# Transformer block: dilated attention with relative bias, spatial gating and feed-forward

A Trainium2 kernel in Tile, and a series of changes to it. Each change is traced through the code, then its result is given.

The kernel runs one block over 256 tokens as a list of matmul steps; weights arrive by DMA in chunks of four row blocks through three raw buffers. Each piece is split into a float32r `hi` part and a `lo` remainder in slots handed out by tag, and `run_step` accumulates `hi` and `lo` products in one PSUM bank per output tile before an evacuation function takes over. Attention, spatial gating and parts of the layer-norm and residual work are attached to step numbers through `at` and run after the step, while the tags released through `at` are returned before it. The relative bias is a one-hot matmul whose rows go through a DRAM scratch `scr`, so that a skewed read gives `Bt` one distance per query and key; `mult` then weights the exponentials by how many patterns admit that distance. Semaphores and slot waits are derived automatically from the recorded accesses to each buffer.

## The inputs

The reference program's inputs, by name, type and shape:

~~~text
x: float32 [1, 256, 2048]
w_in: float32 [1, 2048, 9216]
rel_bias: float32 [32, 8]
ln_v_gain: float32 [1, 1024]
ln_v_bias: float32 [1, 1024]
w_spatial: float32 [1, 8, 128, 128]
b_spatial: float32 [1, 8, 128]
w_proj_a: float32 [1, 1024, 2048]
w_proj_b: float32 [1, 1024, 2048]
w_out: float32 [1, 2048, 2048]
ln1_gain: float32 [1, 2048]
ln1_bias: float32 [1, 2048]
w_ff1: float32 [1, 2048, 8192]
b_ff1: float32 [1, 8192]
w_ff2: float32 [1, 8192, 2048]
b_ff2: float32 [1, 2048]
ln2_gain: float32 [1, 2048]
ln2_bias: float32 [1, 2048]
~~~

## The kernel

This version passes the check below.

~~~python
import math
from contextlib import ExitStack
import numpy as np
import concourse.bass as bass
import concourse.tile as tile
from concourse import mybir
from concourse.masks import make_identity
from concourse._compat import with_exitstack
F32 = mybir.dt.float32
F32R = mybir.dt.float32r
I32 = mybir.dt.int32
AF = mybir.ActivationFunctionType
ALU = mybir.AluOpType
AX = mybir.AxisListType
P = 128
S = 256
NT = S // P
D = 2048
H = 8
DH = 128
DA = H * DH
G = 8
DB = G * 128
FF = 4 * D
CW = 512
KC = 4
KH = 2
NRAW = 3
RING = tuple(f"R{i}" for i in range(6))
LOOK = len(RING) - 1
NCT = CW // P
NBUCKET = 32
MAXDIST = 2048
ALPHA = 2.0 ** 0.25
EPS = 1e-5
NEG = -1e30
SCALE = DH ** -0.5
PATTERNS = ((128, 1), (512, 4), (2048, 16))
MAGIC = 0x5F3759DF
def shape_constants():
    m = np.arange(384)
    n = 255 - m
    nf = np.maximum(n, 1).astype(np.float32)
    ex = NBUCKET // 2
    large = ex + (np.log(nf / np.float32(ex)) / np.float32(math.log(MAXDIST / ex))
                  * np.float32(NBUCKET - ex)).astype(np.int32)
    bucket = np.where(n < ex, np.maximum(n, 0), np.minimum(large, NBUCKET - 1))
    def count(k):
        return sum(((k >= 0) & (k % d == 0) & (k <= w)).astype(np.float32) for w, d in PATTERNS)
    oh = np.zeros((P, 384), np.float32)
    oh[bucket, 383 - m] = 1.0
    oh[NBUCKET, 383 - m] = np.where(count(n) > 0, 0.0, NEG)
    mult = count(128 + np.arange(P)[:, None] - np.arange(256)[None, :])
    return oh, mult.astype(np.float32)
@with_exitstack
def block_kernel(ctx: ExitStack, tc: tile.TileContext, xT, x, w_in, rel_bias, lnv_g, lnv_b, wsT, b_sp,
                 w_pa, w_pb, w_out, ln1_g, ln1_b, ln1_gT, ln1_bT, w_ff1, b_ff1, w_ff2, b_ff2, ln2_g, ln2_b,
                 c_oh, c_mult, out):
    nc = tc.nc
    big = ctx.enter_context(tc.tile_pool(name="big", bufs=1))
    raws = ctx.enter_context(tc.tile_pool(name="raws", bufs=NRAW))
    work = ctx.enter_context(tc.tile_pool(name="work", bufs=2))
    small = ctx.enter_context(tc.tile_pool(name="small", bufs=2))
    dram = ctx.enter_context(tc.tile_pool(name="dram", bufs=1, space=bass.MemoryType.DRAM))
    ps = ctx.enter_context(tc.tile_pool(name="ps", bufs=6, space=bass.MemoryType.PSUM))
    psx = ctx.enter_context(tc.tile_pool(name="psx", bufs=2, space=bass.MemoryType.PSUM))
    ctx.enter_context(tc.manual_schedule())
    def f32(ap):
        return ap.bitcast(F32)
    def bcast(src, n, off=0):
        return bass.AP(tensor=src.tensor, offset=src.offset + off, ap=[[0, P], [1, n]])
    def hilo(hi, lo, src):
        nc.scalar.activation(hi, src, AF.Copy)
        nc.vector.tensor_tensor(lo, src, f32(hi), op=ALU.subtract)
    chunks, pieces, steps = [], [], []
    raw_t, load_with, split_with, load_post = {}, {}, {}, {}
    free = []
    state = dict(split=0)
    class Group:
        def __init__(self, src, col, nk, act, mode, evac, row=0, tags=(), sub=None, after=None):
            self.src, self.col, self.nk, self.act, self.mode, self.evac = src, col, nk, act, mode, evac
            self.row, self.tags, self.sub, self.after = row, tags, sub or nc.vector, after
            self.p = {}
    def add_pieces(g, sizes=None, cs=None):
        out = []
        for c in cs or range(g.nk // KC):
            r0 = g.row + c * KC * P
            chunks.append(g.src[r0:r0 + KC * P, g.col:g.col + CW].rearrange("(k p) n -> p k n", p=P))
            k0 = 0
            for n in (sizes or {}).get(c, (KH,) * (KC // KH)):
                out.append(len(pieces))
                pieces.append(dict(g=g, chunk=len(chunks) - 1, k0=k0, k=c * KC + k0, n=n, last=k0 + n == KC, uses=0))
                k0 += n
        return out
    def add_step(piece, part, first=False, last=False):
        pieces[piece]["uses"] += 1
        steps.append((piece, part, first, last))
        return len(steps) - 1
    def add_group(g, sizes=None):
        hs = add_pieces(g, sizes)
        for h in hs:
            add_step(h, "all", h == hs[0], h == hs[-1])
    def issue_load(j):
        if j >= len(chunks):
            return
        raw_t[j] = raws.tile([P, KC, CW], F32, name="raw")
        parts = [(h["k0"], h["n"]) for h in pieces if h["chunk"] == j] if j == 0 else [(0, KC)]
        for k0, n in parts:
            nc.sync.dma_start(raw_t[j][:, k0:k0 + n, :], chunks[j][:, k0:k0 + n, :])
            if j in load_with:
                load_with[j](k0, n)
    def emit_splits():
        while state["split"] < len(pieces):
            h = pieces[state["split"]]
            tags = h["g"].tags
            tag = next((t for t in free if t in tags), None) or next((t for t in free if t in RING), None)
            if tag is None:
                return
            free.remove(tag)
            if h["chunk"] in split_with:
                split_with[h["chunk"]](h["k0"], h["n"])
            n = h["n"]
            t = big.tile([P, 2, KH, CW], F32R, name="w2", tag=tag)
            h["tag"], h["hi"], h["lo"] = tag, t[:, 0, :n, :], t[:, 1, :n, :]
            sl = raw_t[h["chunk"]][:, h["k0"]:h["k0"] + n, :]
            if h["g"].sub is nc.gpsimd:
                nc.vector.tensor_copy(h["hi"], sl)
            else:
                nc.scalar.activation(h["hi"], sl, AF.Copy)
            h["g"].sub.tensor_tensor(h["lo"], sl, f32(h["hi"]), op=ALU.subtract)
            state["split"] += 1
            if h["last"]:
                issue_load(h["chunk"] + NRAW)
                for f in load_post.pop(h["chunk"], []):
                    f()
    def bank(g, i):
        if i not in g.p:
            g.p[i] = ps.tile([P, CW], F32, name="mm")
        return g.p[i]
    def run_step(s):
        piece, part, first, last = steps[s]
        h = pieces[piece]
        g, n, k0 = h["g"], h["n"], h["k"]
        hi, lo = h["hi"], h["lo"]
        if g.mode == "as":
            toks = range(NT) if part == "all" else [part]
            for i in toks:
                t, cs = (i[0], slice(i[1] * S, (i[1] + 1) * S)) if isinstance(i, tuple) else (i, slice(0, CW))
                p = bank(g, i)[:, cs]
                for kk in range(n):
                    av = g.act(k0 + kk)
                    ah, al = av[:, t * P:(t + 1) * P], av[:, S + t * P:S + (t + 1) * P]
                    nc.tensor.matmul(p, ah, hi[:, kk, cs], start=first and kk == 0, stop=False)
                    nc.tensor.matmul(p, ah, lo[:, kk, cs], start=False, stop=False)
                    nc.tensor.matmul(p, al, hi[:, kk, cs], start=False, stop=last and kk == n - 1)
        else:
            toks = {"lo01": (0, 1), "lo23": (2, 3)}.get(part, range(NCT))
            for ot in toks:
                p = bank(g, ot)
                ws_ = slice(ot * P, (ot + 1) * P)
                for kk in range(n):
                    av = g.act(k0 + kk)
                    st, en = first and kk == 0, last and kk == n - 1
                    if part == "all":
                        nc.tensor.matmul(p, hi[:, kk, ws_], av, start=st, stop=False)
                    if part in ("all", "lo01", "lo23"):
                        nc.tensor.matmul(p[:, :S], lo[:, kk, ws_], av[:, :S], start=False, stop=en)
                    if part in (0, 1):
                        ts = slice(part * P, (part + 1) * P)
                        nc.tensor.matmul(p.rearrange("p (a t) -> p a t", a=2)[:, :, ts], hi[:, kk, ws_],
                                         av.rearrange("p (a t) -> p a t", a=2)[:, :, ts], start=st, stop=False)
        h["uses"] -= 1
        if h["uses"] == 0:
            free.append(h["tag"])
        if last:
            for i in toks:
                g.evac(i, g.p.pop(i))
            if g.after and not g.p:
                g.after()
    later, rounds = [], []
    def halves(p, bias=None):
        t = work.tile([P, S], F32, name="half", tag="half", bufs=3)
        if bias is None:
            nc.scalar.activation(t, p[:, S:], AF.Copy)
        else:
            nc.scalar.activation(t, p[:, S:], AF.Identity, bias=bias)
        s = work.tile([P, S], F32, name="sum", tag="sum", bufs=7)
        nc.vector.tensor_tensor(s, p[:, :S], t, op=ALU.add)
        return s
    def quads(name, tags):
        return [big.tile([P, 4, 2 * S], F32R, name=f"{name}{i}", tag=t) for i, t in enumerate(tags)]
    xs = quads("xs", [f"S1{i}" for i in range(4)])
    qT = big.tile([P, H, S], F32, name="qT", tag="A0")
    kT = big.tile([P, H, S], F32, name="kT", tag="A1")
    vN = big.tile([P, NT, DA], F32, name="vN", tag="A2")
    Bt = big.tile([P, H, S], F32, name="Bt", tag="A3")
    attnT = quads("attnT", ["A4", "A5"])
    vb = big.tile([P, NT, DB], F32, name="vb", tag="S5")
    lnv = big.tile([P, 2, DB], F32, name="lnv", tag="S6")
    wb = big.tile([P, 2, G, P], F32, name="wb", tag="W")
    ws, bsp = wb[:, 0], wb[:, 1]
    mult = big.tile([P, S], F32, name="mult")
    ident = big.tile([P, P], F32, name="ident")
    bff1 = big.tile([P, FF // P], F32, name="bff1")
    gb1 = big.tile([P, 2, D // P], F32, name="gb1")
    tiles = {}
    def bias_rows():
        rb = work.tile([P, P], F32, name="rb", tag="pt")
        oh = work.tile([P, 384], F32, name="oh", tag="e")
        nc.gpsimd.memset(rb, 0.0)
        nc.gpsimd.memset(rb[NBUCKET:NBUCKET + 1, :H], 1.0)
        nc.sync.dma_start(rb[:NBUCKET, :H], rel_bias)
        nc.sync.dma_start(oh, c_oh)
        tiles["rb"], tiles["oh"] = rb, oh
    def bias_toeplitz():
        pr = psx.tile([P, CW], F32, name="aux")
        nc.tensor.matmul(pr[:, :384], tiles["rb"], tiles["oh"], start=True, stop=True)
        rows = work.tile([H, 384], F32, name="rows", tag="s")
        nc.scalar.activation(rows, pr[:H, :384], AF.Copy)
        scr = dram.tile([H, 384], F32, name="scr")
        nc.gpsimd.dma_start(scr, rows)
        base = scr[:, :]
        nc.gpsimd.dma_start(Bt, bass.AP(tensor=base.tensor, offset=base.offset + 1,
                                        ap=[[1, P], [384, H], [1, S]]))
    att = {}
    def attn_scores(h):
        p = psx.tile([P, CW], F32, name="aux")
        nc.tensor.matmul(p[:, :P], qT[:, h, :P], kT[:, h, :P], start=True, stop=True)
        nc.tensor.matmul(p[:, P:P + S], qT[:, h, P:], kT[:, h, :], start=True, stop=True)
        s = work.tile([P, P + S], F32, name="s", tag="s")
        ng = small.tile([P, NT], F32, name="ng")
        den = small.tile([P, NT], F32, name="den")
        for t, (sl, bt) in enumerate(((slice(0, P), Bt[:, h, P - 1::-1]), (slice(P, P + S), Bt[:, h, ::-1]))):
            nc.vector.scalar_tensor_tensor(s[:, sl], p[:, sl], SCALE, bt, op0=ALU.mult, op1=ALU.add)
            nc.vector.tensor_reduce(ng[:, t:t + 1], s[:, sl], axis=AX.X, op=ALU.max, negate=True)
        e = work.tile([P, P + S], F32, name="e", tag="e")
        for t, (sl, mu) in enumerate(((slice(0, P), mult[:, P:]), (slice(P, P + S), mult))):
            nc.scalar.activation(e[:, sl], s[:, sl], AF.Exp, bias=ng[:, t:t + 1])
            nc.vector.scalar_tensor_tensor(s[:, sl], e[:, sl], 1.0, mu, op0=ALU.mult, op1=ALU.mult,
                                           accum_out=den[:, t:t + 1])
        rec = small.tile([P, NT], F32, name="rec")
        nc.vector.reciprocal(rec, den)
        for t, sl in enumerate((slice(0, P), slice(P, P + S))):
            nc.vector.tensor_scalar(e[:, sl], s[:, sl], rec[:, t:t + 1], None, op0=ALU.mult)
        att[h] = e
    def attn_transpose(h):
        e = att[h]
        p = psx.tile([P, CW], F32, name="aux")
        for c in range(3):
            nc.tensor.transpose(p[:, c * P:(c + 1) * P], e[:, c * P:(c + 1) * P], ident)
        pt = work.tile([P, P + S], F32, name="pt", tag="pt")
        nc.scalar.activation(pt, p[:, :P + S], AF.Copy)
        att[h] = pt
    def attn_values(h):
        pt = att.pop(h)
        p = psx.tile([P, CW], F32, name="aux")
        nc.tensor.matmul(p[:, :S], vN[:, 0, h * DH:(h + 1) * DH], pt[:, :S], start=True, stop=False)
        nc.tensor.matmul(p[:, P:S], vN[:, 1, h * DH:(h + 1) * DH], pt[:, S:], start=False, stop=True)
        d = attnT[h // 4][:, h % 4, :]
        hilo(d[:, :S], d[:, S:], p[:, :S])
    def rsqrt(var, n):
        v = small.tile([P, n], F32, name="rv")
        hv = small.tile([P, n], F32, name="rh")
        y = small.tile([P, n], F32, name="ry")
        t = small.tile([P, n], F32, name="rt")
        nc.vector.tensor_scalar(v, var, EPS, None, op0=ALU.add)
        nc.vector.tensor_scalar(y.bitcast(I32), v.bitcast(I32), 1, None, op0=ALU.arith_shift_right)
        nc.vector.tensor_scalar(hv, v, -0.5, None, op0=ALU.mult)
        nc.vector.tensor_scalar(y.bitcast(I32), y.bitcast(I32), -1.0, float(MAGIC), op0=ALU.mult, op1=ALU.add)
        for _ in range(3):
            if n == 1:
                nc.vector.scalar_tensor_tensor(t, y, hv, y, op0=ALU.mult, op1=ALU.mult)
            else:
                nc.vector.tensor_tensor(t, y, y, op=ALU.mult)
                nc.vector.tensor_tensor(t, t, hv, op=ALU.mult)
            nc.vector.scalar_tensor_tensor(y, t, 1.5, y, op0=ALU.add, op1=ALU.mult)
        return y
    def ln_stats(t):
        mv = small.tile([P, 2], F32, name="mv", bufs=4)
        nc.vector.bn_aggr(mv, tiles["st"][:, t, :, :].rearrange("p a b -> p (a b)"))
        tiles["mv", t], tiles["r", t] = mv, rsqrt(mv[:, 1:2], 1)
    def ln_v_stats():
        st = tiles["vst"]
        mv = small.tile([P, NT, 2], F32, name="mvv")
        for t in range(NT):
            nc.vector.bn_aggr(mv[:, t, :], st[:, t, :, :].rearrange("p a b -> p (a b)"))
        tiles["vmv"], tiles["vr"] = mv, rsqrt(mv[:, :, 1], NT)
    def ln_v(t, c):
        mv, r = tiles["vmv"], tiles["vr"]
        sl = slice(c * CW, (c + 1) * CW)
        nc.vector.scalar_tensor_tensor(vb[:, t, sl], vb[:, t, sl], mv[:, t, 0:1], lnv[:, 0, sl],
                                       op0=ALU.subtract, op1=ALU.mult)
        nc.vector.scalar_tensor_tensor(vb[:, t, sl], vb[:, t, sl], r[:, t:t + 1], lnv[:, 1, sl],
                                       op0=ALU.mult, op1=ALU.add)
    def gmlp(g):
        uT = tiles["uT"]
        if g == 0:
            tiles["gmlpT"] = quads("gmlpT", ["S40", "S41"])
        p = psx.tile([P, CW], F32, name="aux")
        for c in range(NT):
            nc.tensor.matmul(p[:, c * P:(c + 1) * P], vb[:, c, g * P:(g + 1) * P], ws[:, g, :],
                             start=True, stop=True)
        z = work.tile([P, NT, P], F32, name="z", tag="half", bufs=3)
        nc.vector.tensor_tensor(z, p[:, :S].rearrange("p (c i) -> p c i", c=NT),
                                bsp[:, g:g + 1, :].to_broadcast([P, NT, P]), op=ALU.add)
        zz = work.tile([P, S], F32, name="zz", tag="sum", bufs=7)
        nc.vector.tensor_tensor(zz, z.rearrange("p c i -> p (c i)"), uT[:, g, :], op=ALU.mult)
        d = tiles["gmlpT"][g // 4][:, g % 4, :]
        rounds.append((hilo, d[:, :S], d[:, S:], zz))
    def ev_qk(dst, base):
        def ev(ot, p):
            t = work.tile([P, S], F32, name="half", tag="half", bufs=3)
            nc.scalar.activation(t, p[:, S:], AF.Copy)
            nc.vector.tensor_tensor(dst[:, base + ot, :], p[:, :S], t, op=ALU.add)
        return ev
    def ev_v(base):
        def ev(ot, p):
            nc.scalar.activation(vN[:, ot, base:base + CW], p, AF.Copy)
        return ev
    def ev_vb(c):
        def ev(ot, p):
            if c == 0 and ot == 0:
                tiles["vst"] = small.tile([P, NT, 2, 6], F32, name="vst", bufs=1)
            d = vb[:, ot, c * CW:(c + 1) * CW]
            nc.scalar.activation(d, p, AF.Gelu_apprx_tanh)
            nc.vector.bn_stats(tiles["vst"][:, ot, c, :], d)
        return ev
    def ev_u(base):
        def fin(ot, s):
            if base + ot == 0:
                tiles["uT"] = big.tile([P, G, S], F32, name="uT", tag="S6")
            nc.scalar.activation(tiles["uT"][:, base + ot, :], s, AF.Gelu_apprx_tanh)
        def ev(ot, p):
            later.append((fin, ot, halves(p)))
        return ev
    def ev_gate(w, g):
        def fin(ot, s):
            if w == 0 and ot == 0:
                tiles["G", g] = big.tile([P, 2, NCT, S], F32, name="gate", tag=f"A{g}")
            nc.scalar.activation(tiles["G", g][:, w, ot, :], s, AF.Sigmoid)
        def ev(ot, p):
            later.append((fin, ot, halves(p)))
        return ev
    def ev_ya(g):
        def fin(ot, s):
            gt = tiles["G", g]
            nc.vector.tensor_tensor(gt[:, 0, ot, :], gt[:, 0, ot, :], s, op=ALU.mult)
        def ev(ot, p):
            later.append((fin, ot, halves(p)))
        return ev
    def ev_yb(g):
        def fin(ot, s):
            if g == 0 and ot == 0:
                tiles["merged"] = quads("merged", [f"S1{i}" for i in range(4)])
            gt, d = tiles["G", g], tiles["merged"][g][:, ot, :]
            nc.vector.tensor_tensor(s, s, gt[:, 1, ot, :], op=ALU.mult)
            nc.vector.tensor_tensor(s, s, gt[:, 0, ot, :], op=ALU.add)
            rounds.append((hilo, d[:, :S], d[:, S:], s))
        def ev(ot, p):
            later.append((fin, ot, halves(p)))
        return ev
    def start_residual():
        for t in range(NT):
            tiles["y", t] = big.tile([P, D], F32, name="y", tag=f"S4{t}")
            nc.gpsimd.dma_start(tiles["y", t], x[t * P:(t + 1) * P, :])
        tiles["st"] = small.tile([P, NT, 4, 6], F32, name="st")
    def ev_out(c):
        def ev(t, p):
            y = tiles["y", t][:, c * CW:(c + 1) * CW]
            nc.vector.scalar_tensor_tensor(y, y, ALPHA, p, op0=ALU.mult, op1=ALU.add)
            nc.vector.bn_stats(tiles["st"][:, t, c, :], y)
            if c == 3:
                ln_stats(t)
                normalise(t, 0)
        return ev
    def normalise(t, c):
        z = tiles["y", t][:, c * CW:(c + 1) * CW]
        if c == 0:
            nc.vector.tensor_scalar(z, z, tiles["mv", t][:, 0:1], tiles["r", t], op0=ALU.subtract, op1=ALU.mult)
            neg = tiles["neg", t] = small.tile([P, 1], F32, name="neg")
            nc.vector.scalar_tensor_tensor(neg, tiles["mv", t][:, 0:1], -1.0, tiles["r", t], op0=ALU.mult, op1=ALU.mult)
        else:
            nc.scalar.activation(z, z, AF.Identity, bias=tiles["neg", t], scale=tiles["r", t])
    def ln1_part(t, c):
        if t == 0 and c == 0:
            tiles["hT"] = quads("hT", ["S5", "A4", "A5", "W"])
        p = psx.tile([P, CW], F32, name="aux")
        for kk in range(4):
            k = c * 4 + kk
            nc.tensor.transpose(p[:, kk * P:(kk + 1) * P], tiles["y", t][:, k * P:(k + 1) * P], ident)
        if c < 3:
            normalise(t, c + 1)
        for e in range(2):
            hf = work.tile([P, 2, P], F32, name="hf", tag="se"[e])
            for kk in range(2):
                k = c * 4 + 2 * e + kk
                src, gn, bn = p[:, (2 * e + kk) * P:(2 * e + kk + 1) * P], gb1[:, 0, k:k + 1], gb1[:, 1, k:k + 1]
                if e:
                    nc.vector.tensor_scalar(hf[:, kk, :], src, gn, bn, op0=ALU.mult, op1=ALU.add)
                else:
                    nc.scalar.activation(hf[:, kk, :], src, AF.Identity, bias=bn, scale=gn)
            d = tiles["hT"][c][:, 2 * e:2 * e + 2, :]
            hi, lo = d[:, :, t * P:(t + 1) * P], d[:, :, S + t * P:S + (t + 1) * P]
            if e:
                nc.vector.tensor_copy(hi, hf)
            else:
                nc.scalar.activation(hi, hf, AF.Copy)
            nc.vector.tensor_tensor(lo, hf, f32(hi), op=ALU.subtract)
    def load_wide(key, src, tag):
        tiles[key] = big.tile([P, D], F32, name="wide", tag=tag)
        nc.gpsimd.dma_start(tiles[key], bcast(src, D))
    def residual2(c, part):
        sl = slice(c * CW, (c + 1) * CW)
        bb = tiles["b_ff2"][:, sl]
        if part == 0:
            nc.vector.scalar_tensor_tensor(bb, tiles["ln1_b"][:, sl], ALPHA, bb, op0=ALU.mult, op1=ALU.add)
        else:
            y = tiles["y", part - 1][:, sl]
            nc.vector.scalar_tensor_tensor(y, y, ALPHA, tiles["ln1_g"][:, sl], op0=ALU.mult, op1=ALU.mult)
            nc.vector.tensor_tensor(y, y, bb, op=ALU.add)
    def ev_ff1(f):
        def fin(ot, s):
            if ot == 0:
                tiles["a", f] = big.tile([P, NCT, 2 * S], F32R, name="a", tag=f"A{f % 4}")
            a = tiles["a", f]
            q = work.tile([P, S], F32, name="sq", tag="sum", bufs=7)
            nc.vector.scalar_tensor_tensor(q, s, 0.0, s, op0=ALU.max, op1=ALU.mult)
            rounds.append((hilo, a[:, ot, :S], a[:, ot, S:], q))
        def ev(ot, p):
            k = f * NCT + ot
            later.append((fin, ot, halves(p, bff1[:, k:k + 1])))
        return ev
    NB = FF // 1024
    def ev_ff2(blk, c):
        def ev(i, p):
            t, half = i if isinstance(i, tuple) else (i, None)
            y = tiles["y", t][:, c * CW:(c + 1) * CW]
            if blk == NB - 1 and c == 0:
                tiles["st2", t] = small.tile([P, 8, 6], F32, name="st2")
            if half is None:
                nc.vector.tensor_tensor(y, y, p, op=ALU.add)
            else:
                ys = y[:, half * S:(half + 1) * S]
                nc.vector.tensor_tensor(ys, ys, p[:, half * S:(half + 1) * S], op=ALU.add)
            if blk == NB - 1:
                for e in range(2) if half is None else (half,):
                    nc.vector.bn_stats(tiles["st2", t][:, 2 * c + e, :], y[:, e * S:(e + 1) * S])
                if c == 3 and half in (None, 1):
                    ln2(t)
        return ev
    def ln2(t):
        gn, bn, y = tiles["ln2_g"], tiles["ln2_b"], tiles["y", t]
        cs = [slice(c * CW, (c + 1) * CW) for c in range(4)]
        mv = small.tile([P, 2], F32, name="mv", bufs=4)
        nc.vector.bn_aggr(mv, tiles["st2", t].rearrange("p a b -> p (a b)"))
        neg = small.tile([P, 1], F32, name="neg")
        nc.vector.tensor_scalar(neg, mv[:, 0:1], -1.0, None, op0=ALU.mult)
        for c in (3, 2):
            nc.scalar.activation(y[:, cs[c]], y[:, cs[c]], AF.Identity, bias=neg)
            nc.gpsimd.tensor_tensor(y[:, cs[c]], y[:, cs[c]], gn[:, cs[c]], op=ALU.mult)
        r = rsqrt(mv[:, 1:2], 1)
        nc.scalar.activation(y[:, cs[3]], y[:, cs[3]], AF.Copy, scale=r)
        nc.gpsimd.tensor_tensor(y[:, cs[3]], y[:, cs[3]], bn[:, cs[3]], op=ALU.add)
        rows = out[t * P:(t + 1) * P, :]
        nc.scalar.dma_start(rows[:, cs[3]], y[:, cs[3]])
        for c, parts in ((0, 1), (2, 1), (1, 2)):
            if c < 2:
                nc.vector.scalar_tensor_tensor(y[:, cs[c]], y[:, cs[c]], mv[:, 0:1], gn[:, cs[c]],
                                               op0=ALU.subtract, op1=ALU.mult)
            w = CW // parts
            for k in range(parts):
                sl = slice(c * CW + k * w, c * CW + (k + 1) * w)
                nc.vector.scalar_tensor_tensor(y[:, sl], y[:, sl], r, bn[:, sl], op0=ALU.mult, op1=ALU.add)
                nc.sync.dma_start(rows[:, sl], y[:, sl])
    def quad(key):
        return lambda k: tiles[key][k // 4][:, k % 4, :]
    tiles["xs"], tiles["attnT"] = xs, attnT
    actx = quad("xs")
    side = {}
    def at(s, f, *a):
        side.setdefault(s, []).append((f, a))
    o_q, o_k, o_v = 0, DA, 2 * DA
    o_u, o_vb, o_ga, o_gb = 3 * DA, 3 * DA + DB, 3 * DA + 2 * DB, 3 * DA + 2 * DB + D
    gs = [Group(w_in, o_v + i * CW, 16, actx, "as", ev_v(i * CW)) for i in range(2)]
    for c in range(4):
        for g in gs:
            hs = add_pieces(g, {0: (1,) * KC} if g is gs[0] else None, (c,))
            for h in hs:
                add_step(h, "all", c == 0 and h == hs[0], c == 3 and h == hs[-1])
    for i in range(2):
        add_group(Group(w_in, o_q + i * CW, 16, actx, "ws", ev_qk(qT, i * NCT)))
    for i in range(2):
        add_group(Group(w_in, o_k + i * CW, 16, actx, "ws", ev_qk(kT, i * NCT)))
    at(len(steps) - 10, bias_toeplitz)
    s_att = len(steps)
    for h in range(H):
        at(s_att + 1 + 2 * h, attn_scores, h)
        at(s_att + 4 + 2 * h, attn_transpose, h)
        at(s_att + 6 + 2 * h, attn_values, h)
    for i in range(2):
        add_group(Group(w_in, o_vb + i * CW, 16, actx, "as", ev_vb(i)))
    at(len(steps), ln_v_stats)
    for i in range(4):
        at(len(steps) + 1 + i, ln_v, i % 2, i // 2)
    for i in range(2):
        add_group(Group(w_in, o_u + i * CW, 16, actx, "ws", ev_u(i * NCT)))
    for g in range(G):
        at(len(steps) + 3 + 2 * g, gmlp, g)
    for i in range(4):
        add_group(Group(w_in, o_ga + i * CW, 16, actx, "ws", ev_gate(0, i)))
    for i in range(4):
        add_group(Group(w_in, o_gb + i * CW, 16, actx, "ws", ev_gate(1, i)))
    for i in range(4):
        add_group(Group(w_pa, i * CW, 8, quad("attnT"), "ws", ev_ya(i)))
        add_group(Group(w_pb, i * CW, 8, quad("gmlpT"), "ws", ev_yb(i), after=start_residual if i == 3 else None))
    for i in range(3):
        add_group(Group(w_out, i * CW, 16, quad("merged"), "as", ev_out(i)))
    spare = ("A0", "A1", "A2", "A3", "S6")
    wide = tuple(f"S1{i}" for i in range(4))
    at(len(steps), free.extend, spare)
    g = Group(w_out, 3 * CW, 16, quad("merged"), "as", ev_out(3), tags=spare)
    hs = add_pieces(g)
    for t in range(NT):
        for h in hs:
            s = add_step(h, t, h == hs[0], h == hs[-1])
        for c in range(4):
            at((s + 4 + c + (c == 3) if t == 0 else s + 5 + c), ln1_part, t, c)
    at(s + 9, free.extend, wide)
    g = Group(w_ff1, 0, 16, quad("hT"), "ws", ev_ff1(0), tags=spare, sub=nc.gpsimd)
    hs = add_pieces(g)
    for part in (0, 1, "lo01", "lo23"):
        for h in hs:
            s = add_step(h, part, part == 0 and h == hs[0], part not in (0, 1) and h == hs[-1])
    at(s + 1, load_wide, "ln2_b", ln2_b, "S6")
    def ff1(f):
        add_group(Group(w_ff1, f * CW, 16, quad("hT"), "ws", ev_ff1(f), tags=wide if f == 1 else ()))
    def ff2(blk, c):
        return Group(w_ff2, c * CW, 8, lambda k: tiles["a", 2 * blk + k // NCT][:, k % NCT, :], "as",
                     ev_ff2(blk, c), row=blk * 1024, tags=("A4", "A5", "W") if blk == NB - 1 else ())
    ff1(1)
    for key, src, tag in (("b_ff2", b_ff2, "S10"), ("ln1_b", ln1_b, "S11"), ("ln1_g", ln1_g, "S12"),
                          ("ln2_g", ln2_g, "S13")):
        at(len(steps) - 1, load_wide, key, src, tag)
    for i in range(4):
        for j in range(3):
            at(len(steps) + 4 + 3 * i + j, residual2, i, j)
    for b in range(1, NB):
        ff1(2 * b)
        ff1(2 * b + 1)
        if b == NB - 1:
            at(len(steps), free.extend, ("A4", "A5", "W"))
        for c in range(4):
            add_group(ff2(b - 1, c))
    for c in range(2):
        add_group(ff2(NB - 1, c))
    gs = [ff2(NB - 1, c) for c in range(2, 4)]
    hss = [add_pieces(g) for g in gs]
    for part, hs in ((0, hss[0]), (0, hss[1]), (1, hss[0]), ((1, 0), hss[1]), ((1, 1), hss[1])):
        for h in hs:
            add_step(h, part, h == hs[0], h == hs[-1])
    xr = xT.rearrange("(k p) s -> p k s", p=P)
    xraw = [big.tile([P, 8, S], F32, name="xraw", tag=f"S4{i}") for i in range(2)]
    def load_x(c):
        def f(k0, n):
            k = (c % 2) * 4 + k0
            nc.sync.dma_start(xraw[c // 2][:, k:k + n, :], xr[:, c * 4 + k0:c * 4 + k0 + n, :])
        return f
    def split_x(c):
        def f(k0, n):
            if c == 0:
                ks = [(k0, n)]
            else:
                ks = [(0, KC)] if k0 == 0 else []
            for k, m in ks:
                src = xraw[c // 2][:, (c % 2) * 4 + k:(c % 2) * 4 + k + m, :]
                hi, lo = xs[c][:, k:k + m, :S], xs[c][:, k:k + m, S:]
                nc.vector.tensor_copy(hi, src)
                nc.vector.tensor_tensor(lo, src, f32(hi), op=ALU.subtract)
        return f
    load_with.update({2 * c: load_x(c) for c in range(4)})
    split_with.update({2 * c: split_x(c) for c in range(4)})
    free.extend(RING)
    for j in range(NRAW):
        issue_load(j)
    make_identity(nc, ident)
    wide_loads = [(lnv[:, i, :], bcast(s, DB)) for i, s in enumerate((lnv_g, lnv_b))]
    wide_loads += [(ws, wsT), (bsp.rearrange("p g i -> p (g i)"), bcast(b_sp, DB)), (bff1, b_ff1),
                   (gb1[:, 0, :], ln1_gT), (gb1[:, 1, :], ln1_bT), (mult, c_mult)]
    for i, (d, s) in enumerate(wide_loads):
        load_post[7 + i] = [lambda d=d, s=s: nc.sync.dma_start(d, s)]
    load_post[6] = [bias_rows]
    def mask_spatial():
        nc.gpsimd.affine_select(ws, ws, pattern=[[0, G], [1, P]], compare_op=ALU.is_ge, fill=0.0,
                                base=0, channel_multiplier=-1)
    at(s_att, mask_spatial)
    for s in range(len(steps)):
        for f, a in side.get(s, []):
            if f == free.extend:
                f(*a)
        emit_splits()
        for _ in range(len(rounds)):
            f, *a = rounds.pop(0)
            f(*a)
        for _ in range(1 + (len(later) > 4) if later else 0):
            f, *a = later.pop(0)
            f(*a)
        run_step(s)
        for f, a in side.get(s, []):
            if f != free.extend:
                f(*a)
_OUTS = [((S, D), 'float32')]
def kernel(**inputs):
    import concourse.bacc as _bacc
    from concourse.bass_utils import run_bass_kernel_spmd as _run
    a = {k: np.asarray(v) for k, v in inputs.items()}
    oh, mult = shape_constants()
    c = np.ascontiguousarray
    feeds = [
        ("xT", c(a["x"][0].T)), ("x", c(a["x"][0])), ("w_in", c(a["w_in"][0])), ("rel_bias", c(a["rel_bias"])),
        ("lnv_g", c(a["ln_v_gain"][0])), ("lnv_b", c(a["ln_v_bias"][0])),
        ("wsT", c(a["w_spatial"][0].transpose(2, 0, 1))), ("b_sp", c(a["b_spatial"][0].reshape(-1))),
        ("w_pa", c(a["w_proj_a"][0])), ("w_pb", c(a["w_proj_b"][0])), ("w_out", c(a["w_out"][0])),
        ("ln1_g", c(a["ln1_gain"][0])), ("ln1_b", c(a["ln1_bias"][0])),
        ("ln1_gT", c(a["ln1_gain"][0].reshape(D // P, P).T)), ("ln1_bT", c(a["ln1_bias"][0].reshape(D // P, P).T)),
        ("w_ff1", c(a["w_ff1"][0])), ("b_ff1", c(a["b_ff1"][0].reshape(FF // P, P).T)),
        ("w_ff2", c(a["w_ff2"][0])), ("b_ff2", c(a["b_ff2"][0])),
        ("ln2_g", c(a["ln2_gain"][0])), ("ln2_b", c(a["ln2_bias"][0])),
        ("c_oh", oh), ("c_mult", mult),
    ]
    nc = _bacc.Bacc("TRN2", target_bir_lowering=False, num_devices=1, dynamic_dma_scratch_size=8192)
    arrays, args = {}, []
    for name, v in feeds:
        arrays[f"in_{name}_dram"] = v
        args.append(nc.dram_tensor(f"in_{name}_dram", v.shape, mybir.dt.from_np(v.dtype), kind="ExternalInput").ap())
    args.append(nc.dram_tensor("out_0_dram", (S, D), F32, kind="ExternalOutput").ap())
    with tile.TileContext(nc) as tc:
        block_kernel(tc, *args)
    r = _run(nc, [arrays], core_ids=[0])
    return r.results[0]["out_0_dram"].reshape(1, S, D)
~~~

## The check

Each version is built for the chip and then run in the instruction-level simulator with its race detector on. The run must end, and the outputs must be finite and agree with the reference within bounds. A version can fail by a data race (a PSUM bank conflict among them), a semaphore race, a deadlock, NaN or inf, wrong values, a read of memory that it has not written, or a refusal by the build. The simulator fills memory that was never written with NaN and refuses most reads of bytes that still belong to an earlier tile. Tile gives a tile its slot at its first write; tiles of one tag take their slots in the order in which the code first writes them, while other ready work may be reordered; a deadlock over slots is found when the kernel is built.

## Change 1, to the kernel above

~~~diff
--- before.py
+++ after.py
@@ -217,11 +217,11 @@
         nc.tensor.matmul(pr[:, :384], tiles["rb"], tiles["oh"], start=True, stop=True)
         rows = work.tile([H, 384], F32, name="rows", tag="s")
         nc.scalar.activation(rows, pr[:H, :384], AF.Copy)
-        scr = dram.tile([H, 384], F32, name="scr")
-        nc.gpsimd.dma_start(scr, rows)
-        base = scr[:, :]
-        nc.gpsimd.dma_start(Bt, bass.AP(tensor=base.tensor, offset=base.offset + 1,
-                                        ap=[[1, P], [384, H], [1, S]]))
+        scr = dram.tile([H, P, 384], F32, name="scr")
+        nc.gpsimd.dma_start(scr, rows[:, None, :].to_broadcast([H, P, 384]))
+        base = scr[:, :, :]
+        nc.gpsimd.dma_start(Bt, bass.AP(tensor=base.tensor, offset=base.offset + P - 1,
+                                        ap=[[383, P], [P * 384, H], [1, S]]))
     att = {}
     def attn_scores(h):
         p = psx.tile([P, CW], F32, name="aux")
~~~

The change writes each row of `rows` 128 times into a larger `scr` and reads `Bt` back with a partition step of 383 from offset `P - 1`, leaving `c_oh` and the reversed `Bt` slices as they were. Two things are to be checked: whether every element read stays inside the written part of `scr`, and whether the reversed slices in `attn_scores` deliver the bias of distance 128 + p - j.

Inside one head the source index is 127 + 383p + j, which equals 384p + (127 - p + j): copy p, column 127 - p + j. For p up to 127 and j up to 255 the column runs from 0 to 382. The largest index is 127 + 48641 + 255 = 49023, and a head owns 49152 elements, all written by the first DMA. Every element read is a written one.

`oh[bucket, 383 - m] = 1.0` with `n = 255 - m` puts distance c - 128 in column c. `Bt[p, h, i]` is therefore distance i - p - 1. `Bt[:, h, ::-1]` takes i = 255 - j and delivers 254 - p - j where 128 + p - j is wanted; the two agree only at p = 63. `Bt[:, h, P - 1::-1]` delivers 126 - p - j for p - j, again right only at p = 63.

Query 128 is p = 0. Its key 0 receives the entry of distance 254, which no pattern admits, so `NEG` drives its exponential to 0 although `mult` is 3. Query 228 loses key 200 in the same way, at -46 for a true 28. The attention weights are wrong.

Verdict: it gives wrong values.

Result: the version gave wrong values.

~~~text
output 0 (1, 256, 2048): relative error 2.968e-02 (under 2e-2 is asked for); farthest at (0, 133, 1667): -271.56768798828125 for -241.3202362060547
~~~

## Change 2, to the kernel above

~~~diff
--- before.py
+++ after.py
@@ -48,8 +48,8 @@
     def count(k):
         return sum(((k >= 0) & (k % d == 0) & (k <= w)).astype(np.float32) for w, d in PATTERNS)
     oh = np.zeros((P, 384), np.float32)
-    oh[bucket, 383 - m] = 1.0
-    oh[NBUCKET, 383 - m] = np.where(count(n) > 0, 0.0, NEG)
+    oh[bucket, m] = 1.0
+    oh[NBUCKET] = np.where(count(n) > 0, 0.0, NEG)
     mult = count(128 + np.arange(P)[:, None] - np.arange(256)[None, :])
     return oh, mult.astype(np.float32)
 @with_exitstack
@@ -217,11 +217,11 @@
         nc.tensor.matmul(pr[:, :384], tiles["rb"], tiles["oh"], start=True, stop=True)
         rows = work.tile([H, 384], F32, name="rows", tag="s")
         nc.scalar.activation(rows, pr[:H, :384], AF.Copy)
-        scr = dram.tile([H, 384], F32, name="scr")
-        nc.gpsimd.dma_start(scr, rows)
-        base = scr[:, :]
-        nc.gpsimd.dma_start(Bt, bass.AP(tensor=base.tensor, offset=base.offset + 1,
-                                        ap=[[1, P], [384, H], [1, S]]))
+        scr = dram.tile([H, P, 384], F32, name="scr")
+        nc.gpsimd.dma_start(scr, rows[:, None, :].to_broadcast([H, P, 384]))
+        base = scr[:, :, :]
+        nc.gpsimd.dma_start(Bt, bass.AP(tensor=base.tensor, offset=base.offset + P - 1,
+                                        ap=[[383, P], [P * 384, H], [1, S]]))
     att = {}
     def attn_scores(h):
         p = psx.tile([P, CW], F32, name="aux")
@@ -230,7 +230,7 @@
         s = work.tile([P, P + S], F32, name="s", tag="s")
         ng = small.tile([P, NT], F32, name="ng")
         den = small.tile([P, NT], F32, name="den")
-        for t, (sl, bt) in enumerate(((slice(0, P), Bt[:, h, P - 1::-1]), (slice(P, P + S), Bt[:, h, ::-1]))):
+        for t, (sl, bt) in enumerate(((slice(0, P), Bt[:, h, P:]), (slice(P, P + S), Bt[:, h, :]))):
             nc.vector.scalar_tensor_tensor(s[:, sl], p[:, sl], SCALE, bt, op0=ALU.mult, op1=ALU.add)
             nc.vector.tensor_reduce(ng[:, t:t + 1], s[:, sl], axis=AX.X, op=ALU.max, negate=True)
         e = work.tile([P, P + S], F32, name="e", tag="e")
~~~

The change stores the one-hot columns in ascending `m`, replicates `rows` 128 times in `scr`, fills `Bt` with a partition step of 383, and reads `Bt` forwards in `attn_scores`. Two things are to be checked: whether `Bt[p, h, j]` holds the bias and mask of distance 128 + p - j for both slices, and whether the read of `scr` through the hand-built pattern waits for its write.

`oh[bucket, m] = 1.0` and `oh[NBUCKET] = np.where(...)` put distance 255 - m in column m. The read index 127 + 383p + j equals 384p + (127 - p + j), so copy p gives column 127 - p + j, between 0 and 382. Its distance is 255 - 127 + p - j = 128 + p - j. `Bt[:, h, :]` uses this for query 128 + p and key j. `Bt[:, h, P:]` shifts j by 128 and gives p - j for query p. Both match `mult`, mask and bias alike.

The first DMA reads `rows` with a zero step over the 128 copies and names each element of `scr` once. The second follows on the same queue, and the Trainium skill's page "DMA: Bandwidth & Descriptors" says that a queue does not order two DMAs; only the completion semaphore does. The hand-built pattern takes `tensor=base.tensor`, where `base = scr[:, :, :]`, so the read is recorded as an access to `scr`. The read-after-write dependency becomes a wait on the full write, and `attn_scores` waits for `Bt` likewise.

Verdict: it passes the check.

Result: the version passed the check.

## Change 3, on top of change 2

~~~diff
--- before.py
+++ after.py
@@ -48,8 +48,8 @@
     def count(k):
         return sum(((k >= 0) & (k % d == 0) & (k <= w)).astype(np.float32) for w, d in PATTERNS)
     oh = np.zeros((P, 384), np.float32)
-    oh[bucket, m] = 1.0
-    oh[NBUCKET] = np.where(count(n) > 0, 0.0, NEG)
+    oh[bucket, 383 - m] = 1.0
+    oh[NBUCKET, 383 - m] = np.where(count(n) > 0, 0.0, NEG)
     mult = count(128 + np.arange(P)[:, None] - np.arange(256)[None, :])
     return oh, mult.astype(np.float32)
 @with_exitstack
~~~

The change puts the columns of `oh` back in the order `383 - m`, while the replicated `scr`, the 383-step read and the forward `Bt` slices stay. Two things are to be checked: whether the `NEG` entries reach `s` exactly where `mult` is zero, and whether element `127 - p + j` of `rows` is the bias of distance 128 + p - j.

With `oh[NBUCKET, 383 - m]` and `n = 255 - m`, column c of `rows` belongs to distance c - 128. `Bt[p, h, j]` is column 127 - p + j, so it carries the entry of distance j - p - 1. `mult[p, j]` is still `count` of 128 + p - j. For query 128, which is p = 0, key 0 gets the entry of distance -1, which is `NEG`, while `mult` there is count(128) = 3. For query 228, p = 100, key 100 also gets -1, at a true distance of 128. Every key j up to p is masked in the second token tile, so the `NEG` entries do not fall where `mult` is zero.

Element 127 - p + j would belong to the right distance only if j - p - 1 = 128 + p - j, that is 2(j - p) = 129, which no integers satisfy. A query's own key, j = 128 + p, receives distance 127 instead of 0. In the first tile `Bt[:, h, P:]` gives 127 - (p - j) for p - j, so unmasked keys carry the bias of another distance as well. `den` and the normalised weights come from these scores, so the attention output is wrong.

Verdict: it gives wrong values.

Result: the version gave wrong values.

~~~text
output 0 (1, 256, 2048): relative error 2.963e-02 (under 2e-2 is asked for); farthest at (0, 129, 1795): -234.3154296875 for -198.73626708984375
~~~

## Change 4, to the kernel above

~~~diff
--- before.py
+++ after.py
@@ -144,7 +144,16 @@
         hi, lo = h["hi"], h["lo"]
         if g.mode == "as":
             toks = range(NT) if part == "all" else [part]
-            for i in toks:
+            if n == 1:
+                ps_ = [bank(g, i) for i in toks]
+                av = g.act(k0)
+                a = [[av[:, e * S + i * P:e * S + (i + 1) * P] for e in range(2)] for i in toks]
+                for i in toks:
+                    nc.tensor.matmul(ps_[i], a[i][0], hi[:, 0], start=first, stop=False)
+                    nc.tensor.matmul(ps_[i], a[i][1], hi[:, 0], start=False, stop=False)
+                for i in toks:
+                    nc.tensor.matmul(ps_[i], a[i][0], lo[:, 0], start=False, stop=False)
+            for i in toks if n > 1 else ():
                 t, cs = (i[0], slice(i[1] * S, (i[1] + 1) * S)) if isinstance(i, tuple) else (i, slice(0, CW))
                 p = bank(g, i)[:, cs]
                 for kk in range(n):
~~~

The change gives one-row-block pieces in `"as"` mode their own path, which issues the two `hi` matmuls for both token tiles before the `lo` matmuls. Two things are to be checked: whether the `start=first` matmul comes first in each bank and all later ones accumulate there, and whether every `n == 1` step has part `"all"` and is never the step that must set `stop`.

`ps_` holds two banks, one per token tile, each [128, 512] in fp32, a full 2 KiB bank. `first` is true only for the piece with k = 0. In that step each bank sees `a[i][0]` by `hi` with `start=first`, then `a[i][1]` by `hi`, and after both tiles `a[i][0]` by `lo`, all with `start=False`. The Trainium skill's page "PSUM — Partial Sum Buffer" states that matmuls complete in program order and that a first matmul clears the bits of its own bank only. So each bank is overwritten once and then accumulated into. The three products per row block are those of the general loop, because columns 0 to 255 of `av` are the high part and 256 to 511 the low part.

Pieces with n = 1 come only from `{0: (1,) * KC}` on `gs[0]`: four pieces of chunk 0, k = 0 to 3. `add_step(h, "all", ...)` gives them both tiles, so `toks` is 0 and 1 and indexes the lists correctly. Their `last` needs `c == 3`, where n is 2 and the general loop sets `stop`. For n = 1 that loop runs over `()`, so no product is added twice.

Verdict: it passes the check.

Result: the version passed the check.

## Change 5, on top of change 2

~~~diff
--- before.py
+++ after.py
@@ -29,6 +29,7 @@
 RING = tuple(f"R{i}" for i in range(6))
 LOOK = len(RING) - 1
 NCT = CW // P
+EARLY = 3
 NBUCKET = 32
 MAXDIST = 2048
 ALPHA = 2.0 ** 0.25
@@ -77,9 +78,9 @@
     free = []
     state = dict(split=0)
     class Group:
-        def __init__(self, src, col, nk, act, mode, evac, row=0, tags=(), sub=None, after=None):
+        def __init__(self, src, col, nk, act, mode, evac, row=0, tags=(), early=None, after=None):
             self.src, self.col, self.nk, self.act, self.mode, self.evac = src, col, nk, act, mode, evac
-            self.row, self.tags, self.sub, self.after = row, tags, sub or nc.vector, after
+            self.row, self.tags, self.early, self.after = row, tags, early, after
             self.p = {}
     def add_pieces(g, sizes=None, cs=None):
         out = []
@@ -109,9 +110,23 @@
             nc.sync.dma_start(raw_t[j][:, k0:k0 + n, :], chunks[j][:, k0:k0 + n, :])
             if j in load_with:
                 load_with[j](k0, n)
+    lows = []
+    def emit_low(h):
+        sl = raw_t[h["chunk"]][:, h["k0"]:h["k0"] + h["n"], :]
+        nc.vector.tensor_tensor(h["lo"], sl, f32(h["hi"]), op=ALU.subtract)
+        if h["last"]:
+            issue_load(h["chunk"] + NRAW)
+            for f in load_post.pop(h["chunk"], []):
+                f()
+    def emit_lows(n):
+        for _ in range(n):
+            emit_low(lows.pop(0))
     def emit_splits():
         while state["split"] < len(pieces):
             h = pieces[state["split"]]
+            early = h["g"].early
+            if lows and early is None:
+                return
             tags = h["g"].tags
             tag = next((t for t in free if t in tags), None) or next((t for t in free if t in RING), None)
             if tag is None:
@@ -123,16 +138,12 @@
             t = big.tile([P, 2, KH, CW], F32R, name="w2", tag=tag)
             h["tag"], h["hi"], h["lo"] = tag, t[:, 0, :n, :], t[:, 1, :n, :]
             sl = raw_t[h["chunk"]][:, h["k0"]:h["k0"] + n, :]
-            if h["g"].sub is nc.gpsimd:
-                nc.vector.tensor_copy(h["hi"], sl)
+            nc.scalar.activation(h["hi"], sl, AF.Copy)
+            state["split"] += 1
+            if early is not None and h["k"] >= early * KH:
+                lows.append(h)
             else:
-                nc.scalar.activation(h["hi"], sl, AF.Copy)
-            h["g"].sub.tensor_tensor(h["lo"], sl, f32(h["hi"]), op=ALU.subtract)
-            state["split"] += 1
-            if h["last"]:
-                issue_load(h["chunk"] + NRAW)
-                for f in load_post.pop(h["chunk"], []):
-                    f()
+                emit_low(h)
     def bank(g, i):
         if i not in g.p:
             g.p[i] = ps.tile([P, CW], F32, name="mm")
@@ -264,9 +275,8 @@
         y = small.tile([P, n], F32, name="ry")
         t = small.tile([P, n], F32, name="rt")
         nc.vector.tensor_scalar(v, var, EPS, None, op0=ALU.add)
-        nc.vector.tensor_scalar(y.bitcast(I32), v.bitcast(I32), 1, None, op0=ALU.arith_shift_right)
-        nc.vector.tensor_scalar(hv, v, -0.5, None, op0=ALU.mult)
-        nc.vector.tensor_scalar(y.bitcast(I32), y.bitcast(I32), -1.0, float(MAGIC), op0=ALU.mult, op1=ALU.add)
+        nc.vector.tensor_scalar(hv, var, EPS, -0.5, op0=ALU.add, op1=ALU.mult)
+        nc.vector.tensor_scalar(y.bitcast(I32), v.bitcast(I32), -0.5, float(MAGIC), op0=ALU.mult, op1=ALU.add)
         for _ in range(3):
             if n == 1:
                 nc.vector.scalar_tensor_tensor(t, y, hv, y, op0=ALU.mult, op1=ALU.mult)
@@ -524,9 +534,12 @@
         for h in hs:
             s = add_step(h, t, h == hs[0], h == hs[-1])
         for c in range(4):
-            at((s + 4 + c + (c == 3) if t == 0 else s + 5 + c), ln1_part, t, c)
+            at(s + 4 + c if t == 0 else s + 5 + 2 * c, ln1_part, t, c)
     at(s + 9, free.extend, wide)
-    g = Group(w_ff1, 0, 16, quad("hT"), "ws", ev_ff1(0), tags=spare, sub=nc.gpsimd)
+    at(s + 3, emit_lows, 1)
+    for i in range(8 - EARLY - 1):
+        at(s + 12 + i, emit_lows, 1)
+    g = Group(w_ff1, 0, 16, quad("hT"), "ws", ev_ff1(0), tags=spare, early=EARLY)
     hs = add_pieces(g)
     for part in (0, 1, "lo01", "lo23"):
         for h in hs:
~~~

The change defers late `lo` subtractions of the first `w_ff1` group through `lows`, respaces `ln1_part`, and folds the shift and negation of the `rsqrt` seed into one multiply by -0.5 plus `MAGIC`. Two things are to be checked: whether the converted integer in `y` is a seed that three iterations bring within bounds, and whether every `lo` and `hT` quarter is written before the matmuls that read it.

The Trainium skill's page "VectorE: DVE Perf Modes" says integer operands are computed in fp32. The bits of v are below 2³¹, where fp32 steps by at most 128, and `float(MAGIC)` rounds to 1597463040. At v = 1 the result is 1064786432, the bits of about 0.966. The roundings amount to under 200 units of 2⁻²³, small beside the 3.4 percent of the seed. The sign is positive, and a trip turns a relative error e into about 1.5e²: 3.4e-2, 1.7e-3, 4.5e-6, then below fp32 resolution. `hv` is -0.5(var + EPS), so three trips suffice.

Let s be the last `w_out` step. Five pieces, k = 6 to 14, enter `lows` before s; they are popped after s + 3 and s + 12 to s + 15, and `"lo01"` starts at s + 17. Each raw slot is reloaded only behind its last `lo`. The quarters of `hT` for tile 0 are written after s - 4 to s - 1 and read from s + 1. For tile 1 they are written after s + 5, s + 7, s + 9 and s + 11, and first read at s + 9, s + 11, s + 13 and s + 15.

Verdict: it passes the check.

Result: the version passed the check.

## Change 6, on top of change 5

~~~diff
--- before.py
+++ after.py
@@ -241,7 +241,7 @@
         s = work.tile([P, P + S], F32, name="s", tag="s")
         ng = small.tile([P, NT], F32, name="ng")
         den = small.tile([P, NT], F32, name="den")
-        for t, (sl, bt) in enumerate(((slice(0, P), Bt[:, h, P:]), (slice(P, P + S), Bt[:, h, :]))):
+        for t, (sl, bt) in enumerate(((slice(0, P), Bt[:, h, P - 1::-1]), (slice(P, P + S), Bt[:, h, ::-1]))):
             nc.vector.scalar_tensor_tensor(s[:, sl], p[:, sl], SCALE, bt, op0=ALU.mult, op1=ALU.add)
             nc.vector.tensor_reduce(ng[:, t:t + 1], s[:, sl], axis=AX.X, op=ALU.max, negate=True)
         e = work.tile([P, P + S], F32, name="e", tag="e")
~~~

The change makes `attn_scores` read `Bt` through reversed slices, `P - 1::-1` and `::-1`, while `oh`, `scr` and the 383-step fill of `Bt` stay unchanged. Two things are to be checked: whether each reversed element is the bias of the distance between its query and key, and whether the `NEG` entries in `s` fall where `mult` is zero, so that `den` sums the intended keys.

`oh[bucket, m]` puts distance 255 - m in column m, and the 383-step read takes column 127 - p + i for `Bt[p, h, i]`. So index i of partition p holds distance 128 + p - i. `Bt[:, h, ::-1]` takes i = 255 - j and delivers p + j - 127 where query 128 + p and key j need 128 + p - j. They are equal only if 2j = 255, so no element has the right distance. `Bt[:, h, P - 1::-1]` takes i = 127 - j and delivers p + j + 1 for p - j, equal only if 2j = -1.

For query 128, p = 0, the delivered distance j - 127 is negative for keys 0 to 126, so all of these carry `NEG` and their exponentials are 0. `mult` is nonzero for keys 0 to 128. `den` therefore sums only keys 127 and 128 out of 129 intended ones. For query 255, its own key receives distance 255, which exceeds 128 and is not a multiple of 4, so it is masked although `mult` is 3. The normalised weights, and the block output built on them, are wrong.

Verdict: it gives wrong values.

Result: the version gave wrong values.

~~~text
output 0 (1, 256, 2048): relative error 2.969e-02 (under 2e-2 is asked for); farthest at (0, 130, 1130): -172.14573669433594 for -209.13040161132812
~~~
